# A change to a kernel

A Trainium2 kernel in raw Bass. Each change is traced through the code before it is run; then its result is given, and at the end why.

## The inputs

From the reference program:

~~~python
D_MODEL = 1024
BATCH = 1
SEQ = 256
DEPTH = 2
CHUNK = 64
MEM_LEN = 256
HEAD_GROUP = 64
A_WIDTH = 384
B_WIDTH = 320
C_WIDTH = 320
MIX_WIDTH = A_WIDTH + B_WIDTH + C_WIDTH
N_MIX_GROUPS = MIX_WIDTH // HEAD_GROUP
C_GROUPS = C_WIDTH // HEAD_GROUP
A_KERNEL = 31
B_KERNEL = 3
GMLP_BLOCK = 128
PROJ_WIDTH = 2 * A_WIDTH + 3 * B_WIDTH + 2 * C_WIDTH
X_HEADS = 4
X_HEAD_DIM = D_MODEL // X_HEADS
D_FF = 2816
N_EXPERTS = 8
TOP_K = 2
D_EXPERT = 3584
N_DENSE = (DEPTH + 1) // 2
N_MOE = DEPTH // 2
EPS = 1e-6
DEPTH_2 = 1
MLSTM_HEADS = 4
MLSTM_HEAD_DIM = 256
MLSTM_WIDTH = MLSTM_HEADS * MLSTM_HEAD_DIM
MLSTM_CHUNK = 128
N_GATE_COLS = 4 * MLSTM_HEADS
LRU_WIDTH = D_MODEL
LRU_BLOCKS = 8
LRU_BLOCK_DIM = LRU_WIDTH // LRU_BLOCKS
LRU_C = 8.0
CONV_WIDTH = 4
CONV_PAD = (2, 1)
PEER_HEADS = 8
PEER_N_KEYS = 128
PEER_N_EXPERTS = PEER_N_KEYS * PEER_N_KEYS
PEER_QUERY_DIM = 256
PEER_HALF = PEER_QUERY_DIM // 2
PEER_TOPK = 16
PEER_TOKEN_BLOCK = 128
_drawn_inputs = setup_inputs
def setup_inputs(seed=0):
    out = dict(first_inputs(seed))
    for name, value in second_inputs(seed + 1).items():
        if name != "x":
            out[name + "_2"] = value
    return out
def setup_inputs(seed=0):
    import zlib
    import numpy as np
    out = dict(_drawn_inputs(seed))
    spreads = {}
    factors = {'norm_x_g': 4.779,
     'mlstm_norm_g_2': 13.619,
     'lru_b_r_2': 122.231,
     'lru_b_i_2': 22.607,
     'final_norm_g_2': 22.434,
     'norm2_g_2': 11.514,
     'lru_conv_b_2': 2.976}
    for name, (base, spread) in spreads.items():
        noise = np.random.default_rng([zlib.crc32(name.encode()), seed]).standard_normal(out[name].shape)
        drawn = base * np.exp(spread * noise) if base else spread * noise
        out[name] = __import__('jax').numpy.asarray(drawn.astype(out[name].dtype))
    for name, factor in factors.items():
        out[name] = (out[name] * factor).astype(out[name].dtype)
    return out
~~~

## The kernel

This version passes the check below. Parts that the changes do not touch are left out, as marked.

~~~python
from contextlib import ExitStack
import concourse.bass as bass
from concourse import mybir
from concourse.alu_op_type import AluOpType as ALU
ACT = mybir.ActivationFunctionType
AX = mybir.AxisListType
F32 = mybir.dt.float32
I32 = mybir.dt.int32
F32R = mybir.dt.float32r
U32 = mybir.dt.uint32
P = 128
EPS = 1e-6
DEPTH, D, SEQ = 2, 1024, 256
KT, TB = D // P, SEQ // P
A_W, BC_W = 384, 320
A_TAPS, B_TAPS, C_TAPS = 31, 3, 4
HEADS, HD = 4, 256
FF, N_EXP, EXP_W = 2816, 8, 3584
FT, ET = FF // P, EXP_W // P
# ... lines 20 to 30 left out
HEAD_BATCHES = TOPK // PAIR_ROWS
# ... lines 32 to 35 left out
BATCH_SLOTS = [(PAIR_ROWS * n, PAIR_ROWS) for n in range(TB * BLOCK_BATCHES - 1)] + [(TB * SLOTS - 2, 1), (TB * SLOTS - 1, 1)]
# ... lines 37 to 42 left out
        for i, first in BUF_JOINS.items():
# ... lines 44 to 58 left out
GATE_UP, DOWN = 4 * CHUNKS, ET // 2
# ... lines 60 to 64 left out
EXP_AHEAD = 4
POOL_EXPERTS = 3
EXP_GROUPS, EXP_V, EXP_A = 32, 16, 16
EXP_MARKS = 2 * CHUNKS + DOWN - 1
class Groups:
    def __init__(self, pe, banks, group_done, took_sems, loads):
        self.pe, self.banks, self.group_done, self.took_sems = pe, banks, group_done, took_sems
        self.total, self.given = 0, {"v": 0, "a": 0}
        self.after, self.took, self.open = {}, {}, []
# ... lines 74 to 77 left out
    def begin(self, who, key):
        n = self.given[who]
        if n >= 4:
            extra = 0 if self.turn is None else self.turn * EXP_V
            self.pe.wait_ge(self.took_sems[who], n - 3 + extra)
        self.given[who] = n + 1
        self.took[key] = n + 1
        self.open.append(key)
        return self.banks[who][n % 4]
    def end(self, mm, key=None):
        key = key or self.open[0]
        self.open.remove(key)
        self.total += 1
        self.after[key] = self.total
        self.tiles_at[key] = len(self.need)
        mm.then_inc(self.group_done, 1)
# ... lines 94 to 104 left out
    def split_tile(self, size, split, dmas=1):
# ... lines 106 to 108 left out
        self.pe.wait_ge(split, j + 1)
# ... lines 110 to 120 left out
        self.given["v"] += EXP_V * (turns - 1)
        self.given["a"] += EXP_A * (turns - 1)
class Experts:
# ... lines 124 to 129 stand in the diff
    def __init__(self, eng, sem):
        self.eng, self.sem, self.n, self.turn, self.per = eng, sem, 0, None, 0
    def value(self, n):
# ... lines 133 to 136 left out
    def settle(self, back=0):
        if self.n > back:
            self.eng.wait_ge(self.sem, self.value(self.n - back))
    def now(self, ins):
        self.then(ins)
        self.settle()
# ... lines 143 to 148 left out
def two_blocks(nc, t, out):
    with ExitStack() as ctx:
        def sb(name, shape, dt=F32):
            return ctx.enter_context(nc.sbuf_tensor(name, shape, dt))
        def sem(name):
            return ctx.enter_context(nc.semaphore(name))
# ... lines 155 to 162 left out
        hF = sb("residual", [P, KT, SEQ])
        xF = sb_under("normed", [P, KT, SEQ])
        xe_flat = sb("gathered_parts", [P, 2 * KT * P + 80], F32R)
        xe_parts = xe_flat[:, XE_AT:XE_AT + 2 * KT * P].rearrange("p (a k s) -> p a k s", a=2, k=KT)
        squares = sb("squares", [P, KT, SEQ])
        ident = sb("ident", [P, P])
        ones = sb("ones", [P, P])
# ... lines 170 to 172 left out
        iota = sb("iota", [P, P])
        gate_bias = sb("gmlp_bias", [P, DEPTH, 3, P])
        spatialT = sb("spatialT", [P, DEPTH, 5, P])
# ... lines 176 to 181 left out
        small = sb("small", [P, 256])
# ... lines 183 to 186 left out
        def view(off, *shape, extra=False):
            n = 1
            for s in shape:
                n *= s
            assert off + n <= (EXTRA if extra else WORK), (off, shape)
            flat = dense[:, EXTRA_AT + off:EXTRA_AT + off + n] if extra else work[:, off:off + n]
            if len(shape) == 1:
                return flat
            names = "abcd"[:len(shape)]
            kw = {c: s for c, s in zip(names, shape)}
            return flat.rearrange(f"p ({' '.join(names)}) -> p {' '.join(names)}", **kw)
# ... lines 198 to 200 left out
        def pair(bank, n=2, w=SEQ):
            return bank[:, 0:n * w].rearrange("p (a b) -> p a b", a=n)
        def c_vec(l, which, k):
            for first, n in which:
                if k < n:
                    return cols[:, first + l * n + k:first + l * n + k + 1]
                k -= n
        MIX_G, X_G, MEM_G, FFN_G = (((first, KT),) for first in (0, 16, 32, 48))
# ... lines 209 to 238 left out
        def raw_tile(j):
            return raw_tiles[:, j % RING, :]
        def low_tile(j):
            return low_tiles[:, j % RING, :]
        def high_tile(j):
            return high_tiles[:, j % RING, :]
# ... lines 245 to 250 left out
        attended_high = by_k(work_parts[:, O_HIGH_AT:O_HIGH_AT + KT * SEQ])
        h_gained = view(3 * TILE_F + X_HIGH_AT, KT, SEQ, extra=True)
        hid_high, hid_low = (work_parts[:, HID_AT + i * FT * SEQ:HID_AT + (i + 1) * FT * SEQ].rearrange("p (f s) -> p f s", f=FT) for i in range(2))
# ... lines 254 to 271 stand in the diff
        qM, kM = view(4120, KT, SEQ), view(6168, KT, SEQ)
        vL = view(8216, TB, D)
        scoresT = view(10264, 2, 2, 2, P)
# ... lines 275 to 278 left out
        gate_cols = squares[:, 0, :].rearrange("p (b g r) -> p b g r", b=TB, g=2)
        g_in, g_fo, g_t, g_z, g_w, g_q, g_b, g_a = (squares[0:64, i, :] for i in range(8))
# ... lines 281 to 323 left out
        group_done = sem("pe_group_done")
        dve_took, act_took = sem("dve_took"), sem("act_took")
        took_sems = {"v": dve_took, "a": act_took}
# ... lines 327 to 330 left out
        sq_ready = sem("squares_ready")
        x_ready = sem("normed_ready")
# ... lines 333 to 351 left out
        gap_ready = sem("logit_gap_ready")
        ratio_ready = sem("expert_ratio_ready")
        share_ready, weighted_ready, first_weighted_ready = sem("expert_shares_ready"), sem("weighted_ready"), sem("first_weighted_ready")
        pick_ready = sem("pick_ready")
# ... lines 356 to 392 left out
        EPS_AP = eps[:, 0:1]
        G = None
        passes = []
# ... lines 396 to 406 left out
        def _(pe):
            nonlocal G
            G = Groups(pe, banks, group_done, took_sems, loads)
            seen = Tally()
            gate_slots = {}
            def transposes(who, key, parts):
                bank = G.begin(who, key)
                for off, a in parts:
                    k, m = a.shape[0], a.shape[1]
                    mm = pe.transpose(bank[0:m, off:off + k], a, ident[0:k, 0:k])
                G.end(mm)
            def sum_features(who, key, src, n=KT, weights=None, w=SEQ):
                bank = G.begin(who, key)
                for k in range(n):
                    a = src(k)
                    mm = pe.matmul(bank[:, 0:w], (weights or ones)[0:a.shape[0], :], a,
                                   start=(k == 0), stop=(k == n - 1))
                G.end(mm)
            def norm_sums(key, parts=4):
                arrived = set()
                def square(k):
                    if k // (KT // parts) not in arrived:
                        arrived.add(k // (KT // parts))
# ... lines 430 to 435 stand in the diff
                    if k not in arrived:
                        arrived.add(k)
                        pe.wait_ge(x_ready, KT * n + k + 1)
                    return xF[:, k, :]
                return x
            def normed_split():
                n, arrived = seen.next("xs") - 1, set()
                def part(name, tiles, sem_):
# ... lines 444 to 469 left out
            def split_group(bank, tile, widths, high_x, low_x):
                high, low = tile
# ... lines 472 to 495 left out
            def mixer(l):
# ... lines 497 to 535 left out
                for p in range(3):
                    n = 2 if p < 2 else 1
                    first = p * P if p < 2 else BC_W - P
# ... lines 539 to 567 left out
            def key_value(l, i):
                high, low = tile = split_tile(KT, 2 * P)
# ... lines 570 to 581 left out
            def attention(l):
# ... lines 583 to 598 left out
                for h in range(HEADS):
                    pe.wait_ge(dve_took, G.took["probsT", l, h])
# ... lines 601 to 609 left out
                def o_low_part(k):
                    pe.wait_ge(dve_took, G.took["o", l, k // 2])
                    return o_low[:, k, :]
                split_linear(("xo", l), "v", (o_high, o_low_part))
            def parts(o, a_high, a_low, b_high, b_low, start, stop):
# ... lines 615 to 617 left out
            def feed_forward():
# ... lines 619 to 627 left out
                for i in range(FFN_DOWN):
                    pe.wait_ge(ffn_hid_split, i + 1)
                    high, low = split_tile(2, D)
                    for r in range(2):
                        f = 2 * i + r
                        for c in range(KT):
                            n_ = slice(c * P, (c + 1) * P)
                            mm = parts(down[c // 2][:, (c % 2) * SEQ:(c % 2 + 1) * SEQ], high[:, r, n_], low[:, r, n_],
                                       hid_high[:, f, :], hid_low[:, f, :], f == 0 and c % 2 == 0, f == FT - 1 and c % 2 == 1)
                            if f == FT - 1 and c % 2 == 1:
                                G.end(mm, ("ffn_down", c // 2))
                    if i < FFN_DOWN - 1:
                        mm.then_inc(ffn_marked, 1)
# ... lines 641 to 657 stand in the diff
                pe.matmul(bank[:, N_EXP:2 * N_EXP], ones[:, :], chosen[:, 0, :], start=True, stop=False)
# ... lines 659 to 667 stand in the diff
                        for j, k in enumerate(tiles):
                            for b in range(TB):
# ... lines 670 to 692 stand in the diff
                        pe.wait_ge(g.took_sems[who], g.took[key] + e * (EXP_V if who == "v" else EXP_A))
                    def split(j, rows_):
                        pe.wait_ge(g.split, e * EXP_TILES + j + 1)
                        return (a.rearrange("p (k n) -> p k n", k=rows_) for a in (high_tile(j), low_tile(j)))
# ... lines 697 to 700 left out
                    def hidden_transposes(c, bank):
                        taken("v", ("up", c))
# ... lines 703 to 705 left out
                    for c in range(CHUNKS):
                        for n_, (who, name) in enumerate((("a", "gate"), ("v", "up"))):
                            bank = g.begin(who, (name, c))
                            for half in range(2):
                                high, low = split(4 * c + 2 * n_ + half, KT // 2)
# ... lines 711 to 721 left out
                    for d in range(DOWN):
                        if d % 2 == 0:
                            pe.wait_ge(g.hidden_split, e * CHUNKS + d // 2 + 1)
                        high, low = split(GATE_UP + d, 2)
                        for i in range(2):
                            f = 2 * d + i
                            for h in range(2):
                                n_ = slice(h * 512, (h + 1) * 512)
                                mm = parts(halves[h], he_high[:, f, :], he_low[:, f, :], high[:, i, n_], low[:, i, n_], f == 0, f == ET - 1)
                                if f == ET - 1:
                                    g.end(mm, ("down", h))
                        if d < DOWN - 1:
                            mark(mm)
# ... lines 735 to 753 stand in the diff
                attention(l)
                if l == 0:
                    feed_forward()
            routing()
            passes[:] = [G, Groups(pe, banks, more_done, more_took, [])]
            for g, name in zip(passes, ("experts", "more")):
# ... lines 760 to 765 left out
            with pe.If(overflow > 0):
                for who in "va":
                    pe.wait_ge(took_sems[who], G.given[who])
                experts(1)
                for who in "va":
                    pe.wait_ge(more_took[who], passes[1].given[who])
# ... lines 772 to 907 left out
            def peer():
# ... lines 909 to 962 left out
                def mix(b, halves, n):
                    pe.wait_ge(diag_ready, n + 1)
                    first, rows_n = BATCH_SLOTS[n]
                    end = n == block_end(b) - 1
# ... lines 967 to 992 left out
                for n in range(N_BATCHES):
                    u, part = unit_of(n), n % HEAD_BATCHES
# ... lines 995 to 1022 left out
        def _(sp):
# ... lines 1024 to 1040 left out
            for l in range(DEPTH):
                w = t["w_in"][l]
                b0 = 2 * A_W
                for first, last in ((A_W, P), (0, P), (b0 + BC_W, 64), (b0 + 2 * BC_W, 64), (b0, 64), (b0 + 4 * BC_W, 64), (b0 + 3 * BC_W, P)):
                    end = first + (A_W if first < b0 else BC_W)
# ... lines 1046 to 1064 left out
            def expert_tiles(g, e, first, last):
                gate, up, down = (t[n_][0].rearrange("e (k p) n -> p (e k) n", p=P) for n_ in ("moe_w_gate", "moe_w_up", "moe_w_down"))
                for j in range(first, last):
                    wait_used(sp, g, e, j)
                    if j < GATE_UP:
                        c, half = j // 4, j % 2
                        src = (gate, up)[j // 2 % 2][:, bass.ds(e * KT + half * (KT // 2), KT // 2), c * 512:(c + 1) * 512]
                    else:
                        src = down[:, bass.ds(e * ET + 2 * (j - GATE_UP), 2), :]
# ... lines 1074 to 1112 left out
            sp.wait_ge(act_took, G.took["key_scores", PHEADS - 1])
            sp.dma_start(final_gain, t["final_norm_g_2"].partition_broadcast(P)).then_inc(gain_loaded, 16)
            for b in range(TB):
                for half in range(2):
                    sp.wait_ge(final_out, 2 * b + half + 1)
# ... lines 1118 to 1121 left out
        def _(pool):
            step = Steps(pool, pool_step)
            pool.memset(ones[:, :], 1.0).then_inc(ones_ready, 1)
# ... lines 1125 to 1130 left out
            step.settle()
            pool.affine_select(out=ident[:, :], in_=ident[:, :], compare_op=ALU.not_equal, fill=1.0, base=0,
# ... lines 1133 to 1137 left out
            step.now(pool.memset(half_ones[0:64, 0:64], 1.0))
            step.now(pool.memset(half_ones[64:P, 64:P], 1.0))
            pool.memset(small[:, 0:1], 0.0).then_inc(consts_ready, 1)
# ... lines 1141 to 1147 stand in the diff
            step.now(pool.memset(s, 0.0))
            pool.affine_select(out=s, in_=s, compare_op=ALU.not_equal, fill=1.0, base=0,
                               pattern=[[-32, 2], [-1, 4], [0, P]], channel_multiplier=1).then_inc(sel_ready, 1)
# ... lines 1151 to 1164 left out
        def _(act):
            seen = Tally()
            step = Steps(act, act_step)
            rounded = 0
            def round_ahead(key):
                nonlocal rounded
                while rounded < len(G.splits) and G.splits[rounded] < G.tiles_at[key] + AHEAD:
                    j, n, size = rounded, G.splits[rounded], G.sizes[rounded]
                    if j >= HIGH_RING:
                        act.wait_ge(*G.freed[G.splits[j - HIGH_RING]])
                    act.wait_ge(loads[n % RING], G.need[n])
                    act.activation(high_tiles[:, j % HIGH_RING, 0:size], raw_tiles[:, n % RING, 0:size], ACT.Copy).then_inc(tiles_rounded, 1)
                    rounded += 1
            def ready(key):
                round_ahead(key)
                act.wait_ge(group_done, G.after[key])
            def take(ins):
                ins.then_inc(act_took, 1)
            params(act)
            def square(src, n=KT):
                act.activation(squares[:, 0:n, :], src, ACT.Square).then_inc(sq_ready, 1)
# ... lines 1186 to 1188 left out
            def banks_of(key):
                return banks["a"][(G.took[key] - 1) % 4]
            def square_parts():
                return [(squares[:, 2 * g:2 * g + 2, :], hF[:, 2 * g:2 * g + 2, :]) for g in range(4)]
            def norm(key, h_key, gain=None):
                for g, (dst, src) in enumerate(square_parts()):
                    round_ahead((h_key, g))
                    act.wait_ge(dve_took, G.took[h_key, g])
                    act.activation(dst, src, ACT.Square).then_inc(sq_ready, 1)
                    if gain is not None:
                        for k in (2 * g, 2 * g + 1):
                            act.activation(x_high[:, k, :], hF[:, k, :], ACT.Copy, scale=gain(k)).then_inc(x_rounded, 1)
                std(key, D)
# ... lines 1202 to 1212 left out
            def mixer(l):
# ... lines 1214 to 1277 left out
                for g in range(4):
                    ready(("group_ms", l, g))
                    take(act.activation(std8[:, 2 * g:2 * g + 2, :], pair(banks_of(("group_ms", l, g))), ACT.Ln,
                                        bias=EPS_AP, scale=1.0 / 64))
                for g in range(4):
                    act.wait_ge(act_took, G.took["group_ms", l, g])
                    s = std8[:, 2 * g:2 * g + 2, :]
                    act.activation(s, s, ACT.Exp, scale=-0.5).then_inc(group_rstd_ready, 1)
                key_value(5)
                round_ahead(("kv", l, 6))
                for k in range(KT):
                    act.wait_ge(y_ready, KT * l + k + 1)
                    act.activation(x_high[:, k, :], yF[:, k, :], ACT.Copy).then_inc(y_rounded, 1)
# ... lines 1291 to 1295 left out
            def attention(l):
# ... lines 1297 to 1301 left out
                for h in range(HEADS):
                    act.wait_ge(max_ready, HEADS * l + h + 1)
                    bank = banks_of(("scores", l, h))
                    for b in range(TB):
                        c = h * TB + b
                        ins = act.activation(probs[:, h, b, :], bank[:, b * SEQ:(b + 1) * SEQ], ACT.Exp, bias=small[:, c:c + 1],
                                             scale=HD ** -0.5, accum_out=small[:, 8 + c:9 + c])
                    take(ins)
                for h in range(HEADS):
                    ready(("o", l, h))
                    bank = banks["v"][(G.took["o", l, h] - 1) % 4]
                    act.activation(attended_high[:, 2 * h:2 * h + 2, :], pair(bank), ACT.Copy).then_inc(o_rounded, 1)
            def feed_forward():
                norm("ffn_ms", ("xo", 0), lambda k: c_vec(0, FFN_G, k))
                seen.next("xs")
                for c in range(FFN_GATE_UP // 2):
                    ready(("ffn", 0, c))
                    act.wait_ge(ffn_gate_scaled, c + 1)
                    if c >= 2:
# ... lines 1321 to 1352 stand in the diff
                    act.activation(high_tile(j), raw_tile(j), ACT.Copy).then_inc(g.high, 1)
                def expert(e, follow):
                    def done(key):
                        act.wait_ge(g.group_done, g.after[key] + e * EXP_GROUPS)
                    def gate(c):
                        done(("gate", c))
                        took_it(act.activation(he[:, c % 2, :], bank_in(("gate", c))[:, :], ACT.Silu))
                    def hidden(c):
                        done(("hidden", c))
                        s, bank = slice(4 * c, 4 * c + 4), pair(bank_in(("hidden", c)), 4, P)
# ... lines 1363 to 1378 left out
                if n:
                    act.wait_ge(group_done, G.experts_done)
# ... lines 1381 to 1448 left out
            def lru_gate(name, d, groups):
                dst, bias = (lru_a, BR) if name == "r" else (lru_u, BI)
                for g in groups:
                    act.wait_ge(group_done, G.after[name, d, g])
                    for i in range(2):
                        k = 2 * g + i
                        ins = act.activation(dst[:, k, :], banks_of((name, d, g))[:, i * SEQ:(i + 1) * SEQ], ACT.Sigmoid,
                                             bias=col(C2 + bias + 8 * d + k))
# ... lines 1457 to 1494 left out
            def peer():
# ... lines 1496 to 1503 left out
                def share(u):
# ... lines 1505 to 1536 left out
                for n in range(N_BATCHES):
                    u, part = unit_of(n), n % HEAD_BATCHES
# ... lines 1539 to 1561 left out
        def _(dve):
            seen = Tally()
            step = Steps(dve, dve_step)
            def ready(key):
                dve.wait_ge(group_done, G.after[key])
            def bank_of(key):
                return banks["v"][(G.took[key] - 1) % 4]
            def take(ins):
                ins.then_inc(dve_took, 1)
            def inverse_std(key):
                dve.wait_ge(act_took, G.took[key])
                step.now(dve.reciprocal(rstd_row[:, :], std_row[:, :]))
            def norm(key, gain):
                inverse_std(key)
                for k in range(KT):
                    dve.scalar_tensor_tensor(xF[:, k, :], hF[:, k, :], gain(k), rstd_row[:, :], ALU.mult, ALU.mult).then_inc(x_ready, 1)
# ... lines 1578 to 1580 left out
            def low_ahead(key):
                nonlocal lows
                while lows < len(G.splits) and G.splits[lows] < G.tiles_at[key] + AHEAD:
                    j, n, size = lows, G.splits[lows], G.sizes[lows]
                    dve.wait_ge(tiles_rounded, j + 1)
                    dve.tensor_tensor(low_tiles[:, n % RING, 0:size], raw_tiles[:, n % RING, 0:size],
                                      high_tiles[:, j % HIGH_RING, 0:size].bitcast(F32), ALU.subtract).then_inc(tiles_split, 1)
                    lows += 1
            def split_x():
                n = seen.next("xs") - 1
                for k in range(KT):
                    dve.wait_ge(x_rounded, KT * n + k + 1)
                    dve.tensor_tensor(x_low[:, k, :], xF[:, k, :], x_high[:, k, :].bitcast(F32), ALU.subtract).then_inc(x_split, 1)
            def add_to_residual(key, follow=None):
                for g in range(4):
                    low_ahead((key, g))
                    if follow is not None and g > 0:
                        follow(g - 1)
                    ready((key, g))
                    s = hF[:, 2 * g:2 * g + 2, :]
# ... lines 1601 to 1606 stand in the diff
                for k in (2 * g, 2 * g + 1):
                    dve.wait_ge(x_rounded, KT * n + k + 1)
                    dve.scalar_tensor_tensor(x_low[:, k, :], hF[:, k, :], c_vec(0, FFN_G, k), x_high[:, k, :].bitcast(F32),
                                             ALU.mult, ALU.subtract).then_inc(x_split, 1)
            def conv(dst, src, taps, weight, bias, tiles, first=0):
                for j in range(first, taps):
                    for k, m in tiles:
                        a = src(k, j)
                        if j == 0 and bias is not None:
                            ins = dve.tensor_scalar(dst[0:m, k, :], a, weight(k, j), bias(k), ALU.mult, ALU.add)
                        elif j == 0:
                            ins = dve.tensor_scalar(dst[0:m, k, :], a, weight(k, j), None, ALU.mult)
                        else:
                            step.settle(len(tiles) - 1)
                            ins = dve.scalar_tensor_tensor(dst[0:m, k, :], a, weight(k, j), dst[0:m, k, :], ALU.mult, ALU.add)
# ... lines 1622 to 1625 left out
            def memory():
                dve.wait_ge(memory_loaded, 32)
                dve.memset(spatialT[64:P, :, :, 0:64], 0.0).then_inc(mask_ready, 1)
                dve.wait_ge(act_took, G.took["mem_ms"])
                step.now(dve.reciprocal(rstd_row[:, :], std_row[:, :]))
                dve.tensor_tensor(mem_hat, mem_hat, rstd_row[:, :].unsqueeze(1).to_broadcast([P, KT, SEQ]), ALU.mult).then_inc(mem_normed, 1)
            def mixer(l):
                if l > 0:
                    dve.wait_ge(dve_took, G.took["ffn_down", 3])
                for k in range(KT):
                    dve.tensor_scalar(h_gained[:, k, :], hF[:, k, :], c_vec(l, MIX_G, k), None, ALU.mult).then_inc(gained_ready, 1)
# ... lines 1637 to 1646 left out
                dve.wait_ge(act_took, G.took["a_gate", l, 1])
# ... lines 1648 to 1698 left out
                for p in range(3):
                    for b in range(TB):
# ... lines 1701 to 1703 left out
                        bias = gate_bias[:, l, p, :]
# ... lines 1705 to 1715 left out
                dve.wait_ge(act_took, G.took["a_var", l])
                dve.wait_ge(centred, seen.next("centred"))
# ... lines 1718 to 1721 left out
                dve.wait_ge(dve_took, G.took["mixed", l, 2, 1])
                for k in range(KT):
                    if k % 2 == 0:
                        dve.wait_ge(group_rstd_ready, 4 * l + k // 2 + 1)
                    dve.scalar_tensor_tensor(yF[:, k, :], yF[:, k, :], c_vec(l, OUT_G, k), std8[:, k, :], ALU.mult, ALU.mult).then_inc(y_ready, 1)
                low_ahead(("kv", l, 6))
                for k in range(KT):
                    dve.wait_ge(y_rounded, KT * l + k + 1)
                    dve.tensor_tensor(y_low[:, k, :], yF[:, k, :], x_high[:, k, :].bitcast(F32), ALU.subtract).then_inc(y_split, 1)
                add_to_residual(("mix_out", l))
            def attention(l):
# ... lines 1733 to 1741 left out
                for h in range(HEADS):
                    dve.wait_ge(act_took, G.took["scores", l, h])
                    r = small[:, 16 + h * TB:16 + (h + 1) * TB]
                    step.now(dve.reciprocal(r, small[:, 8 + h * TB:8 + (h + 1) * TB]))
# ... lines 1746 to 1751 left out
                    ready(("probsT", l, h))
                    take(dve.tensor_copy(probsT[:, h, :, :], pair(bank_of(("probsT", l, h)))))
                for h in range(HEADS):
# ... lines 1755 to 1761 stand in the diff
                inverse_std("ffn_ms")
                for c in range(FFN_GATE_UP // 2):
                    low_ahead(("ffn", 0, c))
# ... lines 1765 to 1769 left out
                    dve.wait_ge(act_took, G.took["ffn", 0, c])
                    h, s = hid[:, c % 2, :, :], slice(2 * c, 2 * c + 2)
                    take(dve.tensor_tensor(h, pair(bank_of(("ffn", 1, c))), sil[:, c % 2, :, :], ALU.mult))
                    dve.wait_ge(dve_took, G.took["ffn", 1, c])
                    step.now(dve.tensor_tensor(h, h, two_rows(), ALU.mult))
                    step.now(dve.tensor_copy(hid_high[:, s, :], h))
# ... lines 1776 to 1787 stand in the diff
                dve.wait_ge(dve_took, G.took["logits"])
                for b in range(TB):
                    step.then(dve.max(top[:, b, :], logits[:, b, :]))
                step.settle()
                for b in range(TB):
# ... lines 1793 to 1806 stand in the diff
                p8 = bank[:, 0:TB * N_EXP].rearrange("p (b e) -> p b e", b=TB)
                step.now(dve.tensor_tensor(place, p8, chosen, ALU.mult))
                step.then(dve.tensor_scalar(place, place, -1.0, None, ALU.add))
                step.now(dve.tensor_reduce(most, bank[:, 2 * N_EXP:3 * N_EXP], AX.X, ALU.max))
# ... lines 1811 to 1816 stand in the diff
                step.now(dve.reciprocal(w_first, total_w))
                step.now(dve.tensor_tensor(w_second, w_first, ratio, ALU.mult))
                for b in range(TB):
                    step.now(dve.tensor_scalar(share[:, b, :], first[:, b, :], w_first[:, b:b + 1], None, ALU.mult))
                    ins = dve.scalar_tensor_tensor(share[:, b, :], second[:, b, :], w_second[:, b:b + 1], share[:, b, :], ALU.mult, ALU.add)
                    if b < TB - 1:
                        step.then(ins)
                ins.then_inc(share_ready, 1)
            def experts(n):
                g = passes[n]
                def bank_in(key):
                    return banks["v"][(g.took[key] - 1) % 4]
                def took_it(ins):
                    ins.then_inc(g.took_sems["v"], 1)
                if n:
                    dve.tensor_scalar(place, place, -float(P), None, ALU.add).then_inc(more_places, 1)
                    dve.wait_ge(more_places, 1)
                def picks(es):
                    for b in range(TB):
                        for e in es:
# ... lines 1837 to 1854 stand in the diff
                def gathered_tokens(n_, key, done):
                    for i, (k, m) in enumerate(((0, 2), (2, 2), (4, 2), (6, 1), (7, 1))):
                        done((key, i))
# ... lines 1858 to 1863 stand in the diff
                        dve.wait_ge(g.group_done, g.after[key] + e * EXP_GROUPS)
                    def up(c):
                        done(("up", c))
                        dve.wait_ge(g.took_sems["a"], g.took["gate", c] + e * EXP_A)
                        s = he[:, c % 2, :]
                        took_it(dve.tensor_tensor(s, bank_in(("up", c))[:, :], s, ALU.mult))
                    def hidden(c):
                        dve.wait_ge(g.took_sems["a"], g.took["hidden", c] + e * EXP_A)
                        s = slice(4 * c, 4 * c + 4)
                        dve.tensor_tensor(he_low[:, s, :], he_all[:, s, :], he_high[:, s, :].bitcast(F32), ALU.subtract).then_inc(g.hidden_split, 1)
                    for j in range(EXP_TILES):
                        if j + EXP_AHEAD < EXP_TILES:
                            low_part(e, j + EXP_AHEAD)
                        elif follow:
                            low_part(e + 1, j + EXP_AHEAD - EXP_TILES)
                        if j < GATE_UP and j % 4 == 3:
                            up(j // 4)
                        elif j <= GATE_UP + 1 and j >= 9 and j % 4 == 1:
# ... lines 1882 to 1905 stand in the diff
            for l in range(DEPTH):
                mixer(l)
                attention(l)
# ... lines 1909 to 1926 left out
            def mlstm():
# ... lines 1928 to 1934 left out
                dve.wait_ge(act_took, G.took["final_ms"])
# ... lines 1936 to 1939 left out
                dve.wait_ge(act_took, G.took["norm1_ms"])
                step.now(dve.reciprocal(mean_row[:, :], std_row[:, :]))
                step.now(dve.tensor_tensor(mean_row[:, :], mean_row[:, :], rstd_row[:, :], ALU.mult))
                for k in range(KT):
                    dve.scalar_tensor_tensor(xF[:, k, :], hF[:, k, :], both_gains[:, k:k + 1], mean_row[:, :], ALU.mult, ALU.mult).then_inc(x_ready, 1)
# ... lines 1945 to 1957 left out
                src = bank_of("gates")[:, 0:32].rearrange("p (b d g h) -> p b d g h", b=TB, d=2, g=2)
                bias = gate_row.rearrange("p (d g h) -> p d g h", d=2, g=2)
                for b in range(TB):
                    for d in range(2):
                        ins = dve.tensor_tensor(gate_cols[:, b, :, 32 * d:32 * d + HEADS], src[:, b, d, :, :], bias[:, d, :, :], ALU.add)
# ... lines 1963 to 2012 left out
                for i in range(2 * HEADS):
# ... lines 2014 to 2039 left out
                    part = hM[:, 2 * h:2 * h + 2, :]
# ... lines 2041 to 2057 left out
            def lru():
                for d in range(2):
# ... lines 2060 to 2065 left out
                    for i in range(2):
                        s = slice(4 * i, 4 * i + 4)
                        step.now(dve.tensor_tensor(half_tmp, lru_a[:, s, :], lru_a[:, s, :], ALU.mult))
                        ins = dve.scalar_tensor_tensor(lru_t[:, s, :], half_tmp, 1.0, lru_t[:, s, :], ALU.add, ALU.mult)
# ... lines 2070 to 2168 left out
            def peer():
# ... lines 2170 to 2205 left out
                for n in range(N_BATCHES):
                    u, part = unit_of(n), n % HEAD_BATCHES
# ... lines 2208 to 2266 left out
~~~

## The check

Each version is built for the chip and then run in the instruction-level simulator with its race detector on. The run must end, and the outputs must be finite and agree with the reference within bounds. A version can fail by a data race, a semaphore race, a deadlock, NaN or inf, wrong values, a read of memory that it has not written, or a refusal by the build. The simulator fills memory that was never written with NaN and refuses most reads of bytes that still belong to an earlier tile.

## Change 1, to the kernel above

~~~diff
--- before.py
+++ after.py
@@ -124,6 +124,7 @@
     def __init__(self, groups, sem, name):
         groups.split, groups.high, groups.marked = (sem(f"{name}_{x}") for x in ("tiles_split", "tiles_rounded", "tile_used"))
         groups.x_high, groups.hidden_split = sem(f"{name}_x_rounded"), sem(f"{name}_hidden_split")
+        groups.weighted_now_ready = sem(f"{name}_weighted_places_ready")
         groups.raw_loads = [sem(f"{name}_tile_loaded{i}") for i in range(RING)]
         groups.used, groups.marks = [], EXP_MARKS
 class Steps:
@@ -254,18 +255,20 @@
         sil, hid = view(4096, 2, 2, SEQ, extra=True), view(5120, 2, 2, SEQ, extra=True)
         xT = view(0, TB, D)
         pick = view(2048, TB, N_EXP + 1, P)
-        put = squares[:, :, :]
+        put, weighted_now = squares[:, 0, :], squares[:, 1, :].rearrange("p (b s) -> p b s", b=TB)
         he = view(4352, 2, 512)
         xe_high, xe_low = xe_parts[:, 0, :, :], xe_parts[:, 1, :, :]
         he_high, he_low = (work_parts[:, HE_AT + i * EXP_W:HE_AT + (i + 1) * EXP_W].rearrange("p (a b) -> p a b", b=P) for i in range(2))
         he_all = view(HE_AT + EXP_W, ET, P)
         ye = view(HE_AT + 2 * EXP_W, D)
-        weighted = view(5376, TB, N_EXP, P)
+        weighted = (spatialT[:, :, :, :].rearrange("p l i s -> p (l i) s")[:, 0:N_EXP, :],
+                    squares[:, 4:KT, :].rearrange("p k (i s) -> p (k i) s", i=2))
         def pairs_of(off):
             return small[:, off:off + TB * N_EXP].rearrange("p (b e) -> p b e", b=TB)
         logits, top, top_at, first, second, chosen, share, place = (pairs_of(16 * i) for i in range(8))
         gap, ratio, total_w, w_first, w_second = (small[:, 128 + 2 * i:130 + 2 * i] for i in range(5))
         counts, most = small[:, 144:152], small[:, 152:153]
+        token_std, token_rstd = small[:, 234:236], small[:, 236:238]
         top_raw = small[:, 160:176].bitcast(U32).rearrange("p (b e) -> p b e", b=TB)
         xm_pad = view(0, KT, SEQ + C_TAPS - 1)
         xm_conv = view(2072, KT, SEQ)
@@ -430,6 +433,16 @@
                         pe.wait_ge(sq_ready, seen.next("sq"))
                     return squares[:, k, :]
                 sum_features("a", key, square)
+            def row_sums(key, parts=4):
+                bank = G.begin("a", key)
+                first = seen.n.get("sq", 0)
+                seen.n["sq"] = first + parts
+                for k in range(KT):
+                    pe.wait_ge(sq_ready, first + k // (KT // parts) + 1)
+                    for b in range(TB):
+                        mm = pe.matmul(bank[:, b:b + 1], squares[:, k, b * P:(b + 1) * P], ones[:, 0:1],
+                                       start=(k == 0 and b == 0), stop=(k == KT - 1 and b == TB - 1))
+                G.end(mm)
             def normed():
                 n, arrived = seen.next("x") - 1, set()
                 def x(k):
@@ -641,17 +654,14 @@
                         G.freed[-1] = (ffn_marked, i + 1)
                 G.free()
             def routing():
-                norm_sums("moe_ms")
                 x = normed()
                 bank = G.begin("v", "logits")
-                for b in range(TB):
-                    for k in range(KT):
+                for k in range(KT):
+                    for b in range(TB):
                         mm = pe.matmul(bank[:, b * N_EXP:(b + 1) * N_EXP], x(k)[:, b * P:(b + 1) * P], router[:, k, :],
-                                       start=(k == 0), stop=(k == KT - 1))
+                                       start=(k == 0 and b == 0), stop=(k == KT - 1 and b == TB - 1))
                 G.end(mm)
-                for b in range(TB):
-                    for half in range(2):
-                        transposes("a", ("xT", b, half), [(i * P, xF[:, 4 * half + i, b * P:(b + 1) * P]) for i in range(4)])
+                row_sums("moe_ms")
                 pe.wait_ge(chosen_ready, 1)
                 bank = G.begin("v", "places")
                 pe.matmul(bank[:, 0:N_EXP], tri[:, :], chosen[:, 0, :], start=True, stop=True)
@@ -659,9 +669,12 @@
                 pe.matmul(bank[:, N_EXP:2 * N_EXP], tri[:, :], chosen[:, 1, :], start=False, stop=True)
                 pe.matmul(bank[:, 2 * N_EXP:3 * N_EXP], ones[:, :], chosen[:, 0, :], start=True, stop=False)
                 G.end(pe.matmul(bank[:, 2 * N_EXP:3 * N_EXP], ones[:, :], chosen[:, 1, :], start=False, stop=True))
+                for b in range(TB):
+                    for half in range(2):
+                        transposes("a", ("xT", b, half), [(i * P, xF[:, 4 * half + i, b * P:(b + 1) * P]) for i in range(4)])
             def experts(n):
                 g = passes[n]
-                def gather(e, key, groups=range(5)):
+                def gather(e, key, groups=range(5), with_put=False):
                     for i in groups:
                         tiles = ((0, 1), (2, 3), (4, 5), (6,), (7,))[i]
                         bank = g.begin("v", (key, i))
@@ -670,23 +683,15 @@
                                 mm = pe.matmul(bank[:, j * P:(j + 1) * P], xT[:, b, k * P:(k + 1) * P],
                                                pick[:, b, bass.ds(e, 1), :].rearrange("p o s -> p (o s)"),
                                                start=(b == 0), stop=(b == TB - 1))
+                        if with_put:
+                            for b in range(TB):
+                                mm = pe.transpose(bank[:, (b + 1) * P:(b + 2) * P], weighted_now[:, b, :], ident[:, :])
                         g.end(mm, (key, i))
                 pe.sem_inc(g.marked, EXP_MARKS)
                 pe.wait_ge(act_took, G.took["xT", TB - 1, 1])
                 pe.wait_ge(pick_ready, 2 * n + 1)
                 gather(0, "first")
-                for e in range(N_EXP):
-                    if n == 0 and e == 0:
-                        pe.wait_ge(first_weighted_ready, 1)
-                    if e == (POOL_EXPERTS if n == 0 else 0):
-                        pe.wait_ge(weighted_ready, n + 1)
-                    bank = g.begin("v" if e < 4 else "a", ("put", e))
-                    for b in range(TB):
-                        mm = pe.transpose(bank[:, b * P:(b + 1) * P], weighted[:, b, e, :], ident[:, :])
-                    g.end(mm)
-                pe.wait_ge(g.took_sems["a"], g.took["put", N_EXP - 1])
-                pe.wait_ge(g.took_sems["v"], g.took["put", 3])
-                pe.wait_ge(pick_ready, 2 * n + 2)
+                pe.wait_ge(g.took_sems["v"], g.took["first", 4])
                 with pe.Fori(0, N_EXP) as e:
                     g.loop(e)
                     def taken(who, key):
@@ -735,19 +740,21 @@
                         if d == 1:
                             hidden_transposes(CHUNKS - 1, last_hidden)
                         elif d == 4:
+                            pe.wait_ge(pick_ready, 2 * n + 2)
                             gather(e + 1, "gather", range(4))
                         elif d == 5:
-                            gather(e + 1, "gather", (4,))
+                            pe.wait_ge(g.weighted_now_ready, e + 1)
+                            gather(e + 1, "gather", (4,), with_put=True)
                     g.used.append((g.group_done, g.total, EXP_GROUPS))
+                    taken("v", ("gather", 4))
                     taken("a", ("down", 1))
                     for k in range(KT):
                         if k % 2 == 0:
                             bank = g.begin("v", ("scatter", k // 2))
                         mm = pe.matmul(bank[:, (k % 2) * SEQ:(k % 2 + 1) * SEQ], ye[:, k * P:(k + 1) * P],
-                                       put[:, bass.ds(e, 1), :].rearrange("p o s -> p (o s)"), start=True, stop=True)
+                                       put, start=True, stop=True)
                         if k % 2 == 1:
                             g.end(mm)
-                    taken("v", ("gather", 4))
                 g.close(N_EXP)
             for l in range(DEPTH):
                 mixer(l)
@@ -1141,7 +1148,7 @@
             pool.wait_ge(share_ready, 1)
             for b in range(TB):
                 for e in range(POOL_EXPERTS):
-                    ins = pool.tensor_scalar(weighted[:, b, e, :], iota[:, :], place[:, b, e:e + 1], share[:, b, e:e + 1], ALU.is_equal, ALU.mult)
+                    ins = pool.tensor_scalar(weighted[b][:, e, :], iota[:, :], place[:, b, e:e + 1], share[:, b, e:e + 1], ALU.is_equal, ALU.mult)
             ins.then_inc(first_weighted_ready, 1)
             pool.wait_ge(x_ready, KT * N_NORMS)
             s = head_sel[0:64, :, :]
@@ -1321,32 +1328,34 @@
                         act.wait_ge(dve_took, G.took["ffn", 1, c - 2])
                     take(act.activation(sil[:, c % 2, :, :], pair(banks_of(("ffn", 0, c))), ACT.Silu))
             def routing():
-                norm("moe_ms", ("xo", 1))
+                for part, (dst, src) in enumerate(square_parts()):
+                    round_ahead((("xo", 1), part))
+                    act.wait_ge(dve_took, G.took[("xo", 1), part])
+                    act.activation(dst, src, ACT.Square).then_inc(sq_ready, 1)
                 seen.next("x")
-                act.activation(small[:, 232:233], EPS_AP, ACT.Exp)
                 g = passes[0]
                 act.wait_ge(*G.before_experts)
                 def first_rounds(*js):
                     for j in js:
                         act.wait_ge(g.raw_loads[j], 16)
                         act.activation(high_tile(j), raw_tile(j), ACT.Copy).then_inc(g.high, 1)
-                first_rounds(0, 1)
+                first_rounds(0)
+                ready("moe_ms")
+                take(act.activation(token_std, banks_of("moe_ms")[:, 0:TB], ACT.Sqrt, bias=EPS_AP, scale=1.0 / D))
                 act.wait_ge(gap_ready, 1)
                 act.activation(ratio, gap, ACT.Exp).then_inc(ratio_ready, 1)
                 for b in range(TB):
                     for half in range(2):
                         ready(("xT", b, half))
-                        take(act.activation(xT[:, b, half * 512:(half + 1) * 512], banks_of(("xT", b, half))[:, :], ACT.Copy))
-                first_rounds(2, 3)
+                        take(act.activation(xT[:, b, half * 512:(half + 1) * 512], banks_of(("xT", b, half))[:, :], ACT.Copy,
+                                            scale=token_rstd[:, b:b + 1]))
+                first_rounds(1, 2, 3)
             def experts(n):
                 g = passes[n]
                 def bank_in(key):
                     return banks["a"][(g.took[key] - 1) % 4]
                 def took_it(ins):
                     ins.then_inc(g.took_sems["a"], 1)
-                for e in range(4, N_EXP):
-                    act.wait_ge(g.group_done, g.after["put", e])
-                    took_it(act.activation(put[:, e, :], bank_in(("put", e))[:, 0:SEQ], ACT.Copy))
                 def round_tile(e, j):
                     wait_used(act, g, e, j)
                     act.wait_ge(g.raw_loads[j % RING], 16 * (j // RING + 1) + e * (16 * EXP_TILES // RING))
@@ -1601,6 +1610,10 @@
                     take(dve.tensor_tensor(s, pair(bank_of((key, g))), s, ALU.add))
                 if follow is not None:
                     follow(3)
+            def gained_tokens(g):
+                dve.wait_ge(dve_took, G.took[("xo", 1), g])
+                for k in (2 * g, 2 * g + 1):
+                    dve.tensor_scalar(xF[:, k, :], hF[:, k, :], c_vec(1, FFN_G, k), None, ALU.mult).then_inc(x_ready, 1)
             def gained_low_parts(g):
                 n = seen.n["xs"]
                 dve.wait_ge(dve_took, G.took[("xo", 0), g])
@@ -1755,7 +1768,7 @@
                     dve.wait_ge(o_rounded, HEADS * l + h + 1)
                     s = slice(2 * h, 2 * h + 2)
                     take(dve.tensor_tensor(o_low[:, s, :], pair(bank_of(("o", l, h))), attended_high[:, s, :].bitcast(F32), ALU.subtract))
-                add_to_residual(("xo", l), gained_low_parts if l == 0 else None)
+                add_to_residual(("xo", l), (gained_low_parts, gained_tokens)[l])
             def feed_forward():
                 seen.next("xs")
                 low_ahead("ffn_ms")
@@ -1776,12 +1789,6 @@
                     dve.tensor_tensor(hid_low[:, s, :], h, hid_high[:, s, :].bitcast(F32), ALU.subtract).then_inc(ffn_hid_split, 1)
                 add_to_residual("ffn_down")
             def routing():
-                norm("moe_ms", lambda k: c_vec(1, FFN_G, k))
-                g = passes[0]
-                def first_low_part(j):
-                    dve.wait_ge(g.high, j + 1)
-                    dve.tensor_tensor(low_tile(j), raw_tile(j), high_tile(j).bitcast(F32), ALU.subtract).then_inc(g.split, 1)
-                first_low_part(0)
                 ready("logits")
                 b8 = bank_of("logits")[:, 0:TB * N_EXP].rearrange("p (b e) -> p b e", b=TB)
                 take(dve.tensor_copy(logits, b8))
@@ -1793,14 +1800,12 @@
                     step.then(dve.max_index(top_raw[:, b, :], top[:, b, :], logits[:, b, :]))
                 step.settle()
                 step.then(dve.tensor_copy(top_at, top_raw))
-                dve.tensor_tensor(gap, top[:, :, 1], top[:, :, 0], ALU.subtract).then_inc(gap_ready, 1)
-                step.settle()
+                step.now(dve.tensor_tensor(gap, top[:, :, 1], top[:, :, 0], ALU.subtract))
                 for b in range(TB):
                     for i, m in ((0, first), (1, second)):
                         step.then(dve.tensor_scalar(m[:, b, :], iota[:, 0:N_EXP], top_at[:, b, i:i + 1], None, ALU.is_equal))
                 step.settle()
                 dve.tensor_tensor(chosen, first, second, ALU.add).then_inc(chosen_ready, 1)
-                first_low_part(1)
                 ready("places")
                 dve.wait_ge(chosen_ready, 1)
                 bank = bank_of("places")
@@ -1811,6 +1816,9 @@
                 take(dve.tensor_scalar(extra_flag[:, 0:1], most, float(P), None, ALU.is_gt))
                 dve.wait_ge(dve_took, G.took["places"])
                 dve.engine_nop().then_inc(routing_ready, 1)
+                dve.wait_ge(act_took, G.took["moe_ms"])
+                step.now(dve.reciprocal(token_rstd, token_std))
+                dve.tensor_tensor(gap, gap, token_rstd, ALU.mult).then_inc(gap_ready, 1)
             def shares():
                 dve.wait_ge(ratio_ready, 1)
                 step.now(dve.tensor_scalar(total_w, ratio, 1.0, None, ALU.add))
@@ -1837,18 +1845,12 @@
                             ins = dve.tensor_scalar(pick[:, b, e, :], iota[:, :], place[:, b, e:e + 1], None, ALU.is_equal)
                     ins.then_inc(pick_ready, 1)
                 picks(range(1))
-                if n == 0:
-                    shares()
-                dve.memset(pick[:, :, N_EXP, :], 0.0)
-                picks(range(1, N_EXP))
                 def weigh(es):
                     for b in range(TB):
                         for e in es:
-                            ins = dve.tensor_scalar(weighted[:, b, e, :], iota[:, :], place[:, b, e:e + 1], share[:, b, e:e + 1],
+                            ins = dve.tensor_scalar(weighted[b][:, e, :], iota[:, :], place[:, b, e:e + 1], share[:, b, e:e + 1],
                                                     ALU.is_equal, ALU.mult)
                     ins.then_inc(weighted_ready, 1)
-                if n:
-                    weigh(range(N_EXP))
                 def low_part(e, j):
                     dve.wait_ge(g.high, e * EXP_TILES + j + 1)
                     dve.tensor_tensor(low_tile(j), raw_tile(j), high_tile(j).bitcast(F32), ALU.subtract).then_inc(g.split, 1)
@@ -1858,6 +1860,8 @@
                         bank = pair(bank_in((key, i)), m, P)
                         dve.tensor_copy(xe_high[:, k:k + m, :], bank).then_inc(g.x_high, 1)
                         dve.wait_ge(g.x_high, n_ * 5 + i + 1)
+                        if key == "gather" and i == 4:
+                            dve.tensor_copy(put, bank_in((key, i))[:, P:3 * P])
                         took_it(dve.tensor_tensor(xe_low[:, k:k + m, :], bank, xe_high[:, k:k + m, :].bitcast(F32), ALU.subtract))
                 def expert(e, follow):
                     def done(key):
@@ -1882,24 +1886,28 @@
                             hidden(j // 4 - 2)
                         elif j == GATE_UP + 3:
                             hidden(CHUNKS - 1)
+                        elif j == 6:
+                            for b in range(TB):
+                                ins = dve.tensor_copy(weighted_now[:, b, :], weighted[b][:, bass.ds(e, 1), :].rearrange("p o s -> p (o s)"))
+                            ins.then_inc(g.weighted_now_ready, 1)
                         elif j == GATE_UP + 5:
                             gathered_tokens(e + 1, "gather", done)
                     for k in range(4):
                         done(("scatter", k))
                         s = hF[:, 2 * k:2 * k + 2, :]
                         took_it(dve.tensor_tensor(s, pair(bank_in(("scatter", k))), s, ALU.add))
-                if n:
-                    for j in range(EXP_AHEAD):
-                        low_part(0, j)
+                low_part(0, 0)
                 gathered_tokens(0, "first", lambda key: dve.wait_ge(g.group_done, g.after[key]))
+                for j in range(1, EXP_AHEAD):
+                    low_part(0, j)
                 if n == 0:
-                    weigh(range(POOL_EXPERTS, N_EXP))
-                for e in range(4):
-                    dve.wait_ge(g.group_done, g.after["put", e])
-                    took_it(dve.tensor_copy(put[:, e, :], bank_in(("put", e))[:, 0:SEQ]))
-                if n == 0:
-                    for j in (2, 3):
-                        low_part(0, j)
+                    shares()
+                dve.memset(pick[:, :, N_EXP, :], 0.0)
+                picks(range(1, N_EXP))
+                dve.wait_ge(share_ready, 1)
+                weigh(range(POOL_EXPERTS if n == 0 else 0, N_EXP))
+                dve.wait_ge(weighted_ready, n + 1)
+                dve.wait_ge(first_weighted_ready, 1)
                 with dve.Fori(0, N_EXP - 1) as e:
                     expert(e, True)
                 expert(N_EXP - 1, False)
~~~

### Trace

1. Hunks in order.
 - `Experts.__init__` gains `weighted_now_ready`, one semaphore per pass.
 - Views: `put` shrinks to `squares[:, 0, :]`. `weighted_now` is `squares[:, 1, :]` as [P, 2, 128]. `weighted` becomes a pair, the first 8 of 10 slots of `spatialT` and `squares[:, 4:8]`. `token_std` and `token_rstd` are `small[:, 234:238]`.
 - PE: adds `row_sums`; `routing` runs logits k-outer, then `row_sums`, places and xT transposes. `gather` gains `with_put`. The eight put groups before the loop are gone. The `pick_ready` wait moves to d == 4, and the `("gather", 4)` wait moves ahead of the scatter.
 - Pool: `weighted[b][:, e, :]`.
 - ACT: squares without `norm`, Sqrt into `token_std`, xT scaled by `token_rstd`, put copies gone.
 - DVE: `gained_tokens`, routing without norm, reordered prologue, put copy in `gathered_tokens`, weighted copy at j == 6.

2. Is the mathematics kept? `gained_tokens` writes xF = hF·gain without the per-token rstd. Logits are then scaled by a positive per-token number, so `max` and `max_index` select the same experts. The gap is corrected by `dve.tensor_tensor(gap, gap, token_rstd, ALU.mult)` before `ratio = exp(gap)`. xT gets `scale=token_rstd[:, b:b + 1]`, with tokens on partitions. `row_sums` uses squares [features, 128 tokens] as the stationary operand and `ones[:, 0:1]` as moving, so column b holds 128 token sums over 8 k tiles. Sqrt(sum/D + EPS) and a reciprocal give rstd in the [P, 2] layout that gap has.

3. Do the new start flags accumulate properly? Logits: start at k=0, b=0 clears the bank's bits. At k=0, b=1, columns 8:16 have clear bits and are overwritten; k=1..7 add. The Trainium skill's PSUM page gives this as one of its two working idioms, for disjoint columns. `row_sums` has the same form on columns 0 and 1. The old form with two starts could not have been interleaved; the new one has a single start.

4. `sq_ready` count: ACT posts four increments, one per pair of k tiles. PE waits first+1 for k=0,1, first+2 for k=2,3, up to first+4 for k=6,7, and sets the tally to first+4. `x_ready`: eight increments from four `gained_tokens` calls. `follow(g-1)` is called for g=1..3 and `follow(3)` after the loop, so all eight tiles are produced.

5. Is hF complete when read? `dve.wait_ge(dve_took, G.took[("xo", 1), g])` guards each pair. xF is now written while PE may still run the later xo groups. Do those groups read bytes under xF? They read `o_high`, which is `attended_high` in `work_parts`, and `o_low`, whose definition is left out, as is `sb_under`. The printed readers of xF are `split_x`, earlier on DVE, the `normed` matmuls and the xT transposes. Nothing printed shows an overlap; this stays the least visible place.

6. Routing cycle? PE: logits, moe_ms, wait `chosen_ready`, places, xT. DVE: logits, chosen, places, then waits act_took for moe_ms, then gap. ACT: squares, `first_rounds(0)`, moe_ms, wait `gap_ready`, Exp, xT. Chosen needs only logits, and moe_ms needs only squares. The fourth xT group reuses the moe_ms bank and waits for its take, which ACT does before gap. No cycle results. `token_rstd` settles by `step.now` before gap's increment, so ACT's scale read is ordered.

7. Prologue of experts, n=0. DVE: picks(0) gives pick_ready 1; `low_part(0, 0)` needs g.high 1 from `first_rounds(0)`. The first gather needs xT, which ACT takes before `first_rounds(1, 2, 3)`. Low parts 1..3 come next, then `shares`, which needs `ratio_ready`, already posted before the xT takes. Pool then gets `share_ready`, writes slots 0..2 and posts `first_weighted_ready`; DVE writes slots 3..7. DVE waits for both before the loop. PE's wait for `("first", 4)` is met by the fifth take. The pick memset precedes the increment that makes pick_ready 2.

8. Are the reused bytes free? `spatialT`: its readers are mixer matmuls, ahead of logits on PE; Pool and DVE write after the logits → gap → share chain. `squares[:, 4:8]`: `row_sums` reads them, and moe_ms done → ACT → DVE → `share_ready` orders the write. The view has 4·2 slots of 128, so index 7 is the last and in bounds. `put` and `weighted_now` are first written inside the loop, later still.

9. Loop, e=0. At j=6 (6%4 = 2, below 9, so no earlier branch matches) DVE copies expert 0's rows and posts 1; PE at d=5 waits 1. Group 4 holds one tile in columns 0:128; the transposes fill 128:256 and 256:384. DVE copies `[:, P:3 * P]` to put before the take, and PE waits `taken("v", ("gather", 4))` before scatter. The [slots, tokens] orientation is what scatter's moving operand needs. e=3: the wait is 4; the earlier transposes finished before DVE took gather 4 of e=2, and put's earlier readers finished before the `("scatter", k)` waits. e=7: gather 8 uses the zeroed pick slot, while put uses slot 7 through the separate `expert(N_EXP - 1, False)`. DVE reaches j = GATE_UP+5 = 33 before any scatter, so the earlier wait does not lock.

10. Group counts: per turn v has 7 up, 5 gather, 4 scatter = 16; a has 7 gate, 7 hidden, 2 down = 16; 32 in all, matching the constants. Removing four puts from each side keeps the bank phase modulo 4.

11. The second pass starts its a groups at n=0 inside the loop, so `if n >= 4` emits no wait for the first four. Could turn e=1 overwrite a bank still unread? PE has passed `taken("a", ("down", 1))` of the previous turn, and ACT takes down 1 last, so the count should cover the turn; the begin lines of `halves` and `last_hidden` are left out. Entry from pass 0 is covered by `pe.wait_ge(took_sems[who], G.given[who])`.

12. Pass two: DVE changes `place` only after having waited `first_weighted_ready`, so Pool's reads are over. `weigh(range(0, 8))` overwrites rows whose only readers were earlier DVE copies; `weighted_ready` reaches 2. The per-pass semaphore starts fresh.

13. Operand legality: the DVE copy reads one SBUF tensor at a register offset; put is a 4-byte PSUM read; the matmul with one column is fp32 with fp32. Pool touches SBUF only. The semaphore total and the other users of `small[:, 234:238]` are left out.

14. Weighing: no printed line gives a fault. The riskiest new access is put's shared slot, rewritten every turn; it is closed by `done(("scatter", k))` before and `taken("v", ("gather", 4))` after. The remaining doubt is the earlier write of xF against unseen aliases. The forecast is a pass.

Verdict before the run: it passes the check (chance of passing: 80 in 100).

### Result

The version failed with a data race.

~~~text
RaceCondition: Single-core race (core 0)
WRITE(squares) without proper synchronization with prior op READ(squares) which is PE instruction #8602, but this WRITE is only synchronized with PE instructions through #8596.
Prior Instruction I-6268 :  PE Matmult out=[dt.float32@banks_set+768:[[4096, 128], [1, 256]]] in=[dt.float32@squares_set:[[2048, 128], [1, 256]], dt.float32@work_set+13520:[[13848, 128], [1, 128]]] start_tensor_calc=True stop_tensor_calc=True tile_size=(128, 128) tile_position=(0, 0)  update:S[pe_group_done]++1
Current Instruction I-13795 : ACT Activation wait:S[dve_took]>=203 out=[dt.float32@squares_set:[[2048, 128], [1, 512]]] in=[dt.float32@residual_set:[[2048, 128], [1, 512]], 0, 1, 0] func=ActivationFunctionType.Square  update:S[squares_ready]++1
~~~

## Trying a fix

The earlier read is PE #8602, a scatter matmul with the 256-wide `put` at row 0 of `squares`. The later write is ACT's 512-wide Square into rows 0 and 1, the first of `square_parts`. ACT's `dve_took` wait for 203 covers PE only through #8596. If each matmul counts one, these are likely k = 7 and k = 1: scatter 0 was taken while scatters 1 to 3 still read `put`. Before the change, expert 7 read row 7, which falls in the last part. The line `put, weighted_now = squares[:, 0, :], ...` moved that read into the first part. `put` must lie in the last part; `weighted` must leave row 7, so rows 2 to 5 take it. A wait would need ACT's final norm, which is left out.

~~~diff
--- before.py
+++ after.py
@@ -256,5 +256,5 @@
         xT = view(0, TB, D)
         pick = view(2048, TB, N_EXP + 1, P)
-        put, weighted_now = squares[:, 0, :], squares[:, 1, :].rearrange("p (b s) -> p b s", b=TB)
+        put, weighted_now = squares[:, KT - 1, :], squares[:, 1, :].rearrange("p (b s) -> p b s", b=TB)
         he = view(4352, 2, 512)
         xe_high, xe_low = xe_parts[:, 0, :, :], xe_parts[:, 1, :, :]
@@ -263,5 +263,5 @@
         ye = view(HE_AT + 2 * EXP_W, D)
         weighted = (spatialT[:, :, :, :].rearrange("p l i s -> p (l i) s")[:, 0:N_EXP, :],
-                    squares[:, 4:KT, :].rearrange("p k (i s) -> p (k i) s", i=2))
+                    squares[:, 2:6, :].rearrange("p k (i s) -> p (k i) s", i=2))
         def pairs_of(off):
             return small[:, off:off + TB * N_EXP].rearrange("p (b e) -> p b e", b=TB)
~~~

Expert 7's scatters again read row 7, as in the passing kernel, whose last Square was already ordered behind them. Rows 1 and 2 to 5 are read only by the transposes and by DVE's copies, all finished before scatter 0 is taken. Four rows still give eight slots, and no view overlaps another. The risk is a left-out user of `squares` or a later fault that this race hid; the loop itself ran through to the scatters without a report. Chance of passing: 85 in 100.

The patched version passed the check.

The run confirms the new rows under the race detector; the patched version was not run on a chip. The patch cures the fault, adds no wait and gives up nothing of the change. The forecast's "read only" is false of the whole program: `row_sums` reads every row, before the views are written. "No view overlaps another" holds only among `put`, `weighted_now` and `weighted`: of the gate views `g_in` to `g_a`, six share rows 1 to 5 and 7 of `squares` with them, and most of their uses are left out. "A wait would need ACT's final norm" is false too: DVE could wait for scatter 3 before its first scatter take, and ACT's wait on `dve_took` would then cover every read of `put`.

## Why change 1 failed

The rule comes from the message and the code: a write must follow the last read, not an earlier read's group. Before the change the index `bass.ds(e, 1)` kept the last expert's reads in the pair of tiles that is rewritten last. The Trainium skill's architecture page calls unsynchronised concurrent access a real hazard, so a chip could scatter with overwritten weights, depending on timing (not run).

The trace in hindsight. Step 8 asked only whether the reused `squares` bytes were free before their first write, and step 9 followed `put` only from turn to turn. Step 14 then named `put` as the riskiest access and closed it with `done(("scatter", k))`. That wait holds back DVE's next copy into `put`, but it does not order ACT's next write to `squares` behind scatters 1 to 3, so step 14's "closed" is false. No step visited the normalisation after the experts.

The printed code was enough to raise the doubt, though ACT's normalisation after the experts is left out: `square_parts` and `norm` show a writer that advances by residual group, and the scatter loop passes `put` to every k.

Step 14's remaining doubt, the early xF write, was misplaced: the patched version keeps that write and passes. The counts in steps 4, 9 and 10 stand.

To carry over. When a change collapses a per-iteration buffer into one fixed slot of shared scratch, check the last iteration's final read against the next phase's writer of that slot. A writer that advances group by group is ordered only behind the groups it has waited for, so the slot's last read must lie in one of those groups or before them, or another wait must order it.
